# A change to a kernel

A Trainium2 kernel in raw Bass. Each change is traced through the code before it is run; then its result is given, and at the end why.

## The inputs

From the reference program:

~~~python
D_MODEL = 1024
BATCH = 1
SEQ = 256
DEPTH = 2
N_MEM = 256
EPS = 1e-6
MOBA_HEADS = 8
MOBA_HEAD_DIM = 64
MOBA_BLOCK = 256
MOBA_TOPK = 3
MOBA_Q_CHUNK = 64
A_WIDTH = MOBA_HEADS * MOBA_HEAD_DIM
POOL_WINDOWS = (2, 4, 8, 16)
POOL_GROUP = 128
POOL_WIDTH = POOL_GROUP * len(POOL_WINDOWS)
EV_IN = 3 * A_WIDTH + POOL_WIDTH
EV_MIX = A_WIDTH + POOL_WIDTH
SGU_GROUPS = 4
SGU_GROUP = 128
SGU_CHUNK = 128
SGU_WIDTH = SGU_GROUPS * SGU_GROUP
DN_HEADS = 4
DN_HEAD_DIM = 128
DN_WIDTH = DN_HEADS * DN_HEAD_DIM
DN_CONV = 4
DN_CHUNK = 64
OD_SPLITS = [2 * SGU_WIDTH, 2 * SGU_WIDTH + 3 * DN_WIDTH,
             2 * SGU_WIDTH + 4 * DN_WIDTH, 2 * SGU_WIDTH + 4 * DN_WIDTH + DN_HEADS]
OD_IN = 2 * SGU_WIDTH + 4 * DN_WIDTH + 2 * DN_HEADS
OD_MIX = SGU_WIDTH + DN_WIDTH
XATTN_HEADS = 4
XATTN_HEAD_DIM = D_MODEL // XATTN_HEADS
D_FF = 256 * ((8 * D_MODEL // 3 + 255) // 256)
FFN_CONV = 3
N_EVEN = (DEPTH + 1) // 2
N_ODD = DEPTH // 2
RET_HEADS = 4
RET_DK = 256
NSA_HD = 64
def setup_inputs(seed=0):
    out = dict(first_inputs(seed))
    for name, value in second_inputs(seed + 1).items():
        if name != "x":
            out[name + "_2"] = value
    return out
def setup_inputs(seed=0):
    import zlib
    import numpy as np
    out = dict(_drawn_inputs(seed))
    spreads = {}
    factors = {'mem_norm': 8.0,
     'norm_xattn': 8.0,
     'sgu_ln_g': 8.0,
     'sgu_ln_b': 8.0,
     'sgu_b': 6.03,
     'dn_norm_g': 6.533,
     'norm_mix_g_2': 5.153,
     'cmp_pos_k_2': 8.0,
     'cmp_pos_v_2': 8.0,
     'norm_ffn_g_2': 5.214,
     'norm_final_g_2': 5.466}
    for name, (base, spread) in spreads.items():
        noise = np.random.default_rng([zlib.crc32(name.encode()), seed]).standard_normal(out[name].shape)
        drawn = base * np.exp(spread * noise) if base else spread * noise
        out[name] = __import__('jax').numpy.asarray(drawn.astype(out[name].dtype))
    for name, factor in factors.items():
        out[name] = (out[name] * factor).astype(out[name].dtype)
    return out
~~~

## The kernel

This version passes the check below. Parts that the changes do not touch are left out, as marked.

~~~python
from contextlib import ExitStack
import math
import numpy as np
import concourse.bass as bass
from concourse import mybir
F32 = mybir.dt.float32
F32R = mybir.dt.float32r
ALU = mybir.AluOpType
ACT = mybir.ActivationFunctionType
AX = mybir.AxisListType
P = 128
SEQ = 256
TT = SEQ // P
D = 1024
KT = D // P
# ... lines 16 to 21 stand in the diff
SGU_G = 4
DN_HEADS, DN_CHUNK, DN_CONV = 4, 64, 4
D_FF = 2816
FF_UNITS = D_FF // 256
FF_TILES = D_FF // P
DOWN_UNITS = (FF_TILES + 3) // 4
RET_HEADS, RET_DV = 4, 512
NSA_HEADS, NSA_GROUPS, NSA_HD = 16, 2, 64
CMP_LEN, CMP_STRIDE = 32, 16
N_CMP = (SEQ - CMP_LEN) // CMP_STRIDE + 1
BUCKETS = 32
CMP_SEEN = (P - CMP_LEN) // CMP_STRIDE + 1
CMP_SHIFT = P // CMP_STRIDE
CMP_TILES = [(0, n) for n in range(CMP_SEEN)] + [(1, n) for n in range(CMP_SHIFT)]
assert N_CMP == CMP_SHIFT + CMP_SEEN
RING = 2
UNIT = 4096
PIECE = 512
PIECES = UNIT // PIECE
REGION = 23300
HIDDEN_AT = 8384
HELD = 4
VALUES = 304
Q_R, K_R, V_R, G_R, Q_N, KV_N, GATE_N, M_A, M_B = 0, 1024, 2048, 4096, 6144, 7168, 7936, 7984, 9008
def rows_of_vectors():
    spec = [("norm_mix", 16), ("mem_norm", 8), ("ffn_conv", 264), ("norm_xattn", 16), ("norm_ffn", 16),
            ("norm_mix_g_2", 16), ("norm_ffn_g_2", 16), ("pool_scale", 4), ("sgu_b", 4),
            ("dn_conv", 48), ("cmp_pos_k_2", 32), ("cmp_pos_v_2", 32), ("final_norm", 8)]
    at, table = 0, {}
    for name, n in spec:
        table[name] = (at, n)
        at += n
    return table, at
def constants():
    i = np.arange(P)
    tok = np.arange(SEQ)
    c = {}
    c["ident"] = np.eye(P, dtype=np.float32)
# ... lines 60 to 79 left out
    end = np.arange(N_CMP) * CMP_STRIDE + CMP_LEN - 1
# ... lines 81 to 85 left out
    bucket = np.where(dist < 0, BUCKETS, np.where(dist < 16, dist, np.minimum(large, BUCKETS - 1)))
# ... lines 87 to 120 left out
        self.full, self.empty = full, empty
# ... lines 122 to 130 left out
    def wait_full(self, eng, key):
        b, n = self.uses[key]
        eng.wait_ge(self.full[b], n + 1)
# ... lines 134 to 138 left out
        self.sem, self.names, self.marked = sem, names, 0
# ... lines 140 to 143 left out
    def after(self, name, i=0):
        return self.sem, i * len(self.names) + self.names.index(name) + 1
def build(nc, I, consts, out):
    ctx = ExitStack()
    with ctx:
        def sb(name, shape, dtype=F32):
            return ctx.enter_context(nc.sbuf_tensor(name, shape, dtype))
        def sem(name):
            return ctx.enter_context(nc.semaphore(name))
# ... lines 153 to 164 left out
        cmpbias = sb("cmpbias", [P, TT, N_CMP, NSA_HEADS])
        rel = sb("rel", [BUCKETS + 1, NSA_HEADS])
# ... lines 167 to 173 left out
        h_stats = sb("h_stats", [P, 4, 6])
# ... lines 175 to 177 left out
        nothing = sb("nothing", [P, P + PIECE], F32R)
# ... lines 179 to 247 left out
        bias, o = at(0, NSA_HEADS, 384)
        c_decay, o = at(o, RET_HEADS, 384)
        c_cos, o = at(o, SEQ)
        c_sin, o = at(o, SEQ)
        c_cmp, o = at(o, TT, N_CMP)
        c_fold, o = at(o, 32)
        assert o <= HIDDEN_AT
        a2 = HIDDEN_AT
        r_qT, o = at(a2, KT, SEQ)
        r_kT, o = at(o, KT, SEQ)
        r_v, o = at(o, RET_HEADS, TT, RET_DV)
        r_g, o = at(o, TT, 2048)
        R_decay, o = at(o, RET_HEADS, 384)
        assert o <= REGION, o
        n_qT, o = at(a2 + 2048, KT, SEQ)
        y_ret, _ = at(a2, TT, D)
        n_ks, o = at(o, NSA_GROUPS, SEQ)
        n_kw, o = at(o, NSA_GROUPS, SEQ)
        n_vs, o = at(o, TT, NSA_GROUPS, NSA_HD)
        n_vw, o = at(o, TT, NSA_GROUPS, NSA_HD)
        n_kc, o = at(o, NSA_GROUPS, 16)
        n_vc, o = at(o, 2, NSA_GROUPS, P)
        n_pc, o = at(o, TT, NSA_HEADS, 32)
        n_pcT, o = at(o, 4, SEQ)
        n_gate, o = at(o, TT, 48)
        n_w2, o = at(o, 2, 2, NSA_HD)
        n_hT, o = at(o, 2, 2, 32)
        n_s, o = at(o, 2, 2 * NSA_HEADS)
        assert o <= REGION, o
        parts = hidden[:, :, :, :].rearrange("p a b c -> p (a b c)")[:, 0:32 * SEQ].rearrange("p (k n) -> p k n", n=SEQ)
        rt_lo, rt_hi = parts[:, 0:16, :], parts[:, 16:32, :]
        n_x = [E[:, 2 + j, :].rearrange("p (l c) -> p l c", l=16) for j in range(2)]
        n_hid = [E[:, j, 0:256] for j in range(2)]
        g_hi, g_lo = f_hi, f_lo
        assert a2 <= HIDDEN_AT
        o = HIDDEN_AT + 2 * FF_TILES * SEQ
        g_s = []
        for _ in range(2):
            v, o = at(o, 2, SEQ)
            g_s.append(v)
        d_sq = d_mixT
# ... lines 289 to 294 stand in the diff
        bank = [ctx.enter_context(nc.psum_tensor(f"bank{b}", [P, 512], F32)) for b in range(8)]
        full = [sem(f"bank_full{b}") for b in range(8)]
        empty = [sem(f"bank_empty{b}") for b in range(8)]
        landed = [[sem(f"half{j}_landed{s}") for j in range(2)] for s in range(RING)]
        unit_read = sem("unit_read")
        w_hi_ready = sem("w_hi_ready")
        w_lo_ready = sem("w_lo_ready")
        piece_started = sem("piece_started")
        rt_hi_ready = sem("rt_hi_ready")
        mixed_hi_ready = sem("mixed_hi_ready")
        mem_split = sem("mem_split")
        x_hi_ready = sem("x_hi_ready")
        ident_loaded = sem("ident_loaded")
        first_rows = sem("first_rows")
        nothing_ready = sem("nothing_ready")
        first_quarter = sem("first_quarter")
        final_square = sem("final_square")
        out_done = sem("out_done")
        gained = sem("gained")
        x_second = sem("x_second")
        row_loads = sem("row_loads")
        table_loads = sem("table_loads")
        x_loads = sem("x_loads")
        mem_loads = sem("mem_loads")
        const_loads = sem("const_loads")
        params_loaded = sem("params_loaded")
# ... lines 321 to 326 stand in the diff
        ms_ready = sem("mean_square_ready")
        rstd_ready = sem("rstd_ready")
        xn_ready = sem("xn_ready")
        xs_ready = sem("xs_ready")
        ff_scaled = sem("ff_scaled")
        vec_ready = sem("vec_ready")
        zero_ready = sem("zero_ready")
        max_ready = sem("max_ready")
        exp_ready = sem("exp_ready")
        p_ready = sem("p_ready")
        ff_in = sem("ff_in")
        ff_conv = sem("ff_conv")
        ff_act = sem("ff_act")
        ff_h = sem("ff_h")
        sgu = sem("sgu_rstd")
        sgu_stats = sem("sgu_stats")
        dn_act = sem("dn_act_steps")
        dn_dve = sem("dn_dve_steps")
        dn_pool = sem("dn_pool_steps")
        rotated = sem("rotated")
        gn_var = sem("gn_variance")
        gn_rstd = sem("gn_rstd")
        gn_out = sem("gn_out")
        nsa_dve = sem("nsa_dve_steps")
        nsa_act = sem("nsa_act_steps")
        stored = sem("stored")
        units = []
        BY_COLUMN_HALVES = {f"{L}up{j}" for L in range(4) for j in range(FF_UNITS)}
        def unit(lst, name, halves):
            lst.append((name, [half if isinstance(half, list) else [half] for half in halves]))
        def column_half(s, j):
            return ring[:, s, j * 2048:(j + 1) * 2048].rearrange("p (k n) -> p k n", k=KT)
        def cols(lst, name, w, c0, width, by_columns=False):
            v = lambda s: ring[:, s, 0:KT * width].rearrange("p (k n) -> p k n", k=KT)
            src = w[:, c0:c0 + width].rearrange("(k p) n -> p k n", p=P)
            if by_columns:
                BY_COLUMN_HALVES.add(name)
                unit(lst, name, [(lambda s, j=j: column_half(s, j), src[:, :, j * 256:(j + 1) * 256]) for j in range(2)])
# ... lines 365 to 397 left out
        for i in range(2):
# ... lines 399 to 416 left out
            BY_COLUMN_HALVES.add(f"{L}kk")
# ... lines 418 to 529 left out
        B = Banks(full, empty)
# ... lines 531 to 541 left out
        xs_table = xs[0:NSA_HEADS, 0, 0:3 * P]
        scratch = nc.dram_tensor("distance_table", (P, NSA_HEADS, 3 * P), F32, kind="Internal").ap()
# ... lines 544 to 552 left out
        def causal_block1():
            return [Pair(("A", m), m, m, n_exp=m, bias=(c_causal, c_causal), gates=None,
# ... lines 555 to 557 left out
                         half=m % 2, first=True, last=True, o_key=("AO", m // 2), o_first=m % 2 == 0, o_last=m % 2 == 1,
# ... lines 559 to 565 left out
        def nsa_heads(i):
            out = []
            gates = n_gate.rearrange("p t (a g) -> p a t g", g=3)
            for m in range(NSA_HEADS // 2):
                for b, (kk, vv) in enumerate(((n_ks, n_vs), (n_kw, n_vw))):
                    g, n = m // 4, 2 * m + b
                    out.append(Pair(("N", i, n), 12 + 16 * i + n, n, n_exp=4 + 16 * i + n,
# ... lines 573 to 576 left out
                                    half=m % 2, first=b == 0, last=b == 1, o_key=("NO", i, m // 2),
# ... lines 578 to 582 left out
        def _(pe):
# ... lines 584 to 608 left out
            def split_channel_major(name, x_hi, x_lo, key=None, second_half=None, before_last=None):
                b0 = 2 * (index[name] % 2)
                for p in range(PIECES):
# ... lines 612 to 616 left out
                    if open_bank and name in AFTER_NORM:
                        mm(bank[b][:, :], nothing[:, 0:P], nothing[:, P:P + PIECE], start=True, stop=False)
# ... lines 619 to 754 left out
            def heads(hs, first=0, behind=None):
                n = len(hs)
                for step in range(first, n + 3):
# ... lines 758 to 761 left out
                    if step == first and behind:
# ... lines 763 to 783 left out
            def values(pair):
# ... lines 785 to 788 left out
                first = kw["first"]
# ... lines 790 to 792 left out
                if kw["extra"] is not None:
                    a = 2 * kw["extra"]
                    mm(bank[b][:, c:c + SEQ], n_vc[:, a % 4 // 2, a // 8, :], n_pcT[:, a // 4, :], start=True, stop=False)
                    first = False
                for par in range(2):
                    B.wait_emptied(pe, (pair.key, "T", par))
                for j in range(2):
                    for par in range(2):
                        pt = turned[:, pair.pt0 + par, :]
                        m = mm(bank[b][HALVES[par], c + j * P:c + SEQ], kw["v"](par, j), pt[:, SEQ * j:SEQ * j + SEQ - j * P],
                               start=first and j == 0, stop=kw["last"] and j == 1)
# ... lines 804 to 849 left out
            for _ in range(WARM):
                mm(bank[0][:, :], nothing[:, 0:P], nothing[:, P:P + PIECE], start=True, stop=True)
# ... lines 852 to 870 left out
                turn_h(f"{L}x", 0)
                channel_major(f"{L}xkv1", (mem_hi, mem_lo))
                turn_h(f"{L}x", 1)
                for j in range(2, 4):
                    token_major(f"{L}xkv{j}", (mem_hi, mem_lo))
                spread_rstd(f"{L}x")
                channel_major(f"{L}xq0", x_parts, key=f"{L}x")
                def early_scores():
                    for n in ("xkv0", "xkv1", "xq0"):
                        for q in range(2):
                            B.wait_emptied(pe, (f"{L}{n}", q))
                    for hd in cross_heads(L)[:2]:
                        scores_cross(hd)
                channel_major(f"{L}xq1", x_parts, second_half=early_scores)
                heads_cross(L, cross_heads(L))
                key = f"{L}f"
                token_major(f"{L}xo0", x_parts, made=lambda k: ("XO", L, k // 2))
                token_major(f"{L}xo1", x_parts, after=lambda: turn_h(key, 0))
            def ffn(L, h_hi, h_lo):
                key = f"{L}f"
                channel_major(f"{L}up0", x_parts, key=key, second_half=lambda: turn_h(key, 1),
                              before_last=lambda: spread_rstd(key))
                for j in range(1, FF_UNITS):
                    channel_major(f"{L}up{j}", x_parts)
                def ready(u):
                    pe.wait_ge(ff_h, L * FF_UNITS + min(2 * (u + 1), FF_UNITS))
                def first_half():
                    if L < 3:
                        turn_h(f"{L + 1}m", 0)
                rows_projection(f"{L}down", DOWN_UNITS, h_hi, h_lo, FF_TILES, ready, first_half)
            B.wait_emptied(pe, ("vec", 0))
            channel_major("eq", x_parts, key="0m", second_half=turn_x)
            spread_rstd("0m")
            channel_major("ek", x_parts)
            token_major("ev", x_parts, after=turn_rows)
            turn_memory()
            pe.wait_ge(zero_ready, 1)
            pe.wait_ge(table_loads, 48)
# ... lines 909 to 918 stand in the diff
                    B.wait_emptied(pe, ("eq", q))
                    B.wait_emptied(pe, ("ek", q))
                for pair in causal_block1()[:EARLY]:
                    scores(pair)
            token_major("ep", x_parts, after=early_heads)
            for t in range(TT):
                B.wait_emptied(pe, ("ev", "t", t))
            def pooled():
                for t in range(TT):
                    B.wait_emptied(pe, ("ep", "t", t))
                pe.wait_ge(const_loads, CONST_LOADS * 16)
                for g in range(4):
                    if g % 2 == 0:
                        B.take(pe, ("pooled", g // 2), 2 + g // 2)
                    for s in range(TT):
                        m = mm(bank[2 + g // 2][:, (g % 2) * SEQ:(g % 2 + 1) * SEQ], e_p[:, s, g * P:(g + 1) * P], c_pool[:, g, s, :],
                               start=s == 0, stop=s == 1)
                    if g % 2:
                        m.then_inc(full[2 + g // 2], 1)
            heads(causal_block1(), first=EARLY, behind=pooled)
            for q in range(2):
                B.wait_emptied(pe, ("pooled", q))
                B.take(pe, ("poolout", q), 2 + q)
                for g in (2 * q, 2 * q + 1):
                    m = mm(bank[2 + q][:, (g % 2) * SEQ:(g % 2 + 1) * SEQ], e_poolw[:, g, :], e_pooled[:, g, :], start=True, stop=True)
                m.then_inc(full[2 + q], 1)
            token_major("0mix0", x_parts, made=lambda k: ("AO", k // 2) if k < 4 else ("poolout", k // 2 - 2))
            token_major("0mix1", x_parts)
            cross(0)
            ffn(0, f_hi, f_lo)
            def token_major_heads(n, c0, b0):
                for t in range(TT):
                    B.take(pe, (n, t), b0 + t)
                    for a in range(4):
                        m = tr(bank[b0 + t][:, a * P:(a + 1) * P], d_cv[:, c0 + a, t * P:(t + 1) * P], ident[:, :])
                    m.then_inc(full[b0 + t], 1)
            def key_products(n, c0, b0):
                for t in range(TT):
# ... lines 957 to 1115 left out
            for i in range(2):
# ... lines 1117 to 1183 left out
                def compressed():
# ... lines 1185 to 1191 left out
                    for g in range(2):
                        for c in range(2):
                            m = mm(bank[5][0:N_CMP, g * NSA_HD:(g + 1) * NSA_HD], n_hT[:, 1, c, g * N_CMP:(g + 1) * N_CMP], n_w2[:, 1, c, :],
                                   start=c == 0, stop=c == 1)
                    m.then_inc(full[5], 1)
                def compressed_scores():
# ... lines 1198 to 1203 left out
                    for t in range(TT):
                        for m_ in range(NSA_HEADS // 2):
                            for par in range(2):
                                at_ = (t * 8 + m_) * N_CMP
                                m = mm(bank[6 + par][:, at_:at_ + N_CMP], n_qT[HALVES[par], m_, t * P:(t + 1) * P],
                                       n_kc[HALVES[par], m_ // 4, 0:N_CMP], start=True, stop=True)
# ... lines 1210 to 1233 left out
                heads(nsa_heads(i), first=EARLY)
# ... lines 1235 to 1249 left out
        def _(sp):
# ... lines 1251 to 1261 left out
            def load_table():
                for j, name in enumerate(("bucket", "bucket_rev")):
                    c = CONST[name][0]
                    sp.dma_start(onehot[j][0:BUCKETS + 1, :], consts[0:BUCKETS + 1, c:c + 512]).then_inc(table_loads, 16)
                sp.dma_start(rel[0:BUCKETS, :], I["rel_bias_2"]).then_inc(table_loads, 16)
# ... lines 1267 to 1302 left out
        def _(pool):
# ... lines 1304 to 1307 left out
            nc.gpsimd.memset(rel[BUCKETS:BUCKETS + 1, :], -FAR).then_inc(zero_ready, 1)
# ... lines 1309 to 1319 left out
            def remainders(*names, first=0, end=None):
                for name in names:
                    for p in range(first, end or pieces(name)):
                        pool.wait_ge(w_hi_ready, first_piece[name] + (p + 1))
                        src, view = piece_of(name, index[name] % RING, p)
                        tt(view(w_lo), src, view(w_hi), ALU.subtract).then_inc(w_lo_ready, 1)
# ... lines 1326 to 1337 left out
            for q in range(2):
                m = tt(mem_lo[:, 4 * q:4 * q + 4, :], memT[:, 4 * q:4 * q + 4, :], mem_hi[:, 4 * q:4 * q + 4, :], ALU.subtract)
# ... lines 1340 to 1353 left out
            ts(mv[:, 0:2, 1], mv[:, 0:2, 1], EPS, None, ALU.add)
            pool.drain()
            tt(mv[:, 0:2, 1], mv[:, 0:2, 1], half[:, 0:2], ALU.pow).then_inc(*sgu_pool.mark("rstd"))
            remainders("odg", first=HELD - 1)
# ... lines 1358 to 1375 left out
            for t in range(TT):
                pool.wait_ge(*DA.after(f"osq{t}"))
                w = np.s_[:, 22, 4 * t:4 * t + 4]
                ts(small[w], small[w], 1.0 / P, EPS, ALU.mult, ALU.add)
                pool.drain()
                tt(small[w], small[w], half[:, 0:4], ALU.pow).then_inc(*DP.mark(f"orstd{t}"))
            remainders("1mix0", first=HELD)
# ... lines 1383 to 1386 left out
            for i in range(2):
# ... lines 1388 to 1398 left out
                for a, following in enumerate((f"{L}gr1", f"{L}gr2", f"{L}gr3", f"{L}ma0")):
# ... lines 1400 to 1402 left out
                    remainders(following, first=HELD - 1)
# ... lines 1404 to 1412 left out
        def _(act):
            A = nc.scalar.activation
            def copy(o, i_, **kw):
                return A(o, i_, ACT.Copy, **kw)
            def round_weights(name, first=0, end=None, read=None):
# ... lines 1418 to 1421 left out
                for p in range(first, end or pieces(name)):
# ... lines 1423 to 1433 left out
                    copy(view(w_hi), src).then_inc(w_hi_ready, 1)
            def mixed_high(*name):
                for t in range(TT):
                    for q in range(2):
                        B.wait_full(act, (*name, t, q))
                        copy(x_hi[:, 4 * q:4 * q + 4, t * P:(t + 1) * P],
                             bank[4 + 2 * t + q][:, :].rearrange("p (a b) -> p a b", a=4)).then_inc(mixed_hi_ready, 1)
            def high_x(key, ks):
                z, g = NORMS.index(key), gains(key)
                for k in ks:
                    half_key, src = turned_bank(key, k)
                    B.wait_full(act, half_key)
                    copy(x_hi[:, k, :], src, scale=g(k)).then_inc(x_hi_ready, 1)
            def high_mix(L, ks):
                for k in ks:
                    B.wait_full(act, ("mixT2", L, k))
                    copy(x_hi[:, k, :], bank[4 + k % 4][:, 0:SEQ]).then_inc(mixed_hi_ready, 1)
# ... lines 1451 to 1458 left out
            def heads(hs, first=0):
                n = len(hs)
                for step in range(n + 2):
                    if first <= step - 1 < n:
# ... lines 1463 to 1472 left out
            def probabilities(pair):
                for par in range(2):
                    B.wait_full(act, (pair.key, "T", par))
                    copy(turned[:, pair.pt0 + par, :], bank[6 * par][:, 0:384]).then_inc(empty[6 * par], 1)
# ... lines 1477 to 1492 left out
            def probabilities_cross(hd):
                B.wait_full(act, (hd.key, "T"))
                b = B.uses[(hd.key, "T")][0]
                copy(turned_cross[:, hd.at % 2, :], bank[b][:, :]).then_inc(empty[b], 1)
            def evacuate(key, dst, **kw):
                b = B.uses[key][0]
                B.wait_full(act, key)
                n = int(np.prod(dst.shape[1:]))
                src = bank[b][:, 0:n]
                if len(dst.shape) == 3:
                    src = src.rearrange("p (a b) -> p a b", a=dst.shape[1])
                f = kw.pop("func", ACT.Copy)
                A(dst, src, f, **kw).then_inc(empty[b], 1)
            def row_loads_of(name):
                r0, count = ROWS[name]
                src, done = vector_rows(I[name]), 0
                while done < count:
                    r = r0 + done
                    k = min(count - done, P - r % P)
                    yield i_rows[r % P:r % P + k, r // P, :], src[done:done + k, :]
                    done += k
            later_rows = [load for name in ROWS if name != "norm_mix" for load in row_loads_of(name)]
            assert len(later_rows) == ROW_LOADS
            (dst, src), = row_loads_of("norm_mix")
            act.dma_start(dst, src).then_inc(first_rows, 16)
            act.wait_ge(ident_loaded, 16)
            copy(PT[:, 0:1], ident[:, 0:1])
            round_weights("eq", 0, 1)
            B.wait_emptied(act, ("vec", 0))
            high_x("0m", (0, 1))
            round_weights("eq", 1, 2)
            high_x("0m", (2, 3))
            round_weights("eq", 2, 5)
            high_x("0m", (4, 5, 6, 7))
            round_weights("eq", 5)
            for p in range(PIECES):
                round_weights("ek", p, p + 1)
                for dst, src in later_rows[2 * p:2 * p + 2]:
                    act.dma_start(dst, src).then_inc(row_loads, 16)
            round_weights("ev")
            B.wait_full(act, "table")
            copy(xs_table, bank[4][0:NSA_HEADS, 0:3 * P]).then_inc(empty[4], 1)
            B.wait_emptied(act, "table")
# ... lines 1536 to 1546 stand in the diff
            heads(causal_block1(), first=EARLY)
            for j in range(2):
                round_weights(f"0mix{j}")
            def cross(L):
                round_weights(f"{L}xkv0")
                for j in range(2):
                    round_weights(f"{L}xkv{j + 1}")
                    high_x(f"{L}x", range(4 * j, 4 * j + 4))
                    for q in range(2):
                        evacuate((f"{L}xkv{j}", q), x_kT[:, 4 * j + 2 * q:4 * j + 2 * q + 2, :])
                for j in range(2):
                    round_weights(f"{L}xkv3" if j == 0 else f"{L}xq0")
                    for t in range(TT):
                        evacuate((f"{L}xkv{j + 2}", "t", t), x_v[:, t, j * 512:(j + 1) * 512])
                round_weights(f"{L}xq1")
                heads_cross(cross_heads(L))
                for j in range(2):
                    round_weights(f"{L}xo{j}")
            def ffn_conv(L):
                first_unit(f"{L}up0", f"{L}f")
                r0 = ROWS["ffn_conv"][0] + L * 3 * 2 * FF_TILES + 2 * 2 * FF_TILES
                def last_tap(j, q):
                    n = L * FF_UNITS + j
                    key = (f"{L}up{j}", q)
                    b = B.uses[key][0]
                    act.wait_ge(ff_scaled, 2 * n + q + 1)
                    if q == 0 and n >= 2:
                        act.wait_ge(ff_h, n - 1)
                    for c in range(2):
                        row = r0 + q * FF_TILES + 2 * j + c
                        m = copy(f_y[j % 2][:, 2 * q + c, :], bank[b][:, c * SEQ:(c + 1) * SEQ], scale=vecs[:, row:row + 1])
                    m.then_inc(ff_in, 1)
                def silu(j):
                    act.wait_ge(ff_conv, L * FF_UNITS + j + 1)
                    A(bank[4 + j % 2][:, :], f_y[j % 2][:, 0:2, :].rearrange("p a b -> p (a b)"), ACT.Silu).then_inc(ff_act, 1)
                for j in range(FF_UNITS):
                    following = f"{L}up{j + 1}" if j + 1 < FF_UNITS else f"{L}down0"
                    if j == 0:
# ... lines 1585 to 1602 left out
            def load_block2(part):
# ... lines 1604 to 1610 left out
                elif part <= BIAS_LOADS:
                    n, a = (part - 1) // 4, (part - 1) % 4 * 4
                    src = bass.AP(scratch.tensor, (255, 127, 255)[n] + a * 3 * P, [[NSA_HEADS * 3 * P - 1, P], [3 * P, 4], [1, P]])
# ... lines 1614 to 1621 left out
            def last_tap(j):
                act.wait_ge(*DV.after(f"scaled{j}"))
                for c in range(4 * j, 4 * j + 4):
                    b = B.uses[(("odq", "odk", "odv")[j], c % 4 // 2)][0]
                    m = copy(d_cv[:, c, :], bank[b][:, c % 2 * SEQ:(c % 2 + 1) * SEQ], scale=vecs[:, r_conv + c:r_conv + c + 1])
# ... lines 1627 to 1659 left out
            copy(small[:, 6:8, :].rearrange("p a b -> p (a b)"), bank[5][:, 0:16])
# ... lines 1661 to 1688 left out
            def high_dmix(ks):
                for k in ks:
                    B.wait_full(act, ("dmixT", k))
                    b = B.uses[("dmixT", k)][0]
                    copy(x_hi[:, k, :], bank[b][:, 0:SEQ]).then_inc(mixed_hi_ready, 1)
# ... lines 1694 to 1713 left out
            for i in range(2):
# ... lines 1715 to 1723 left out
                def retention_high(a):
                    for t in range(TT):
                        B.wait_full(act, ("rT", L, a, t))
                        copy(rt_hi[:, 4 * a:4 * a + 4, t * P:(t + 1) * P],
# ... lines 1728 to 1757 left out
                def hidden_copy(j):
                    B.wait_full(act, ("hid", L, j))
                    copy(n_hid[j], bank[6][:, 0:256]).then_inc(empty[6], 1)
# ... lines 1761 to 1768 left out
                act.wait_ge(zero_ready, i + 2)
                B.wait_full(act, ("kc", L))
                for par in range(2):
                    for g in range(2):
                        m = copy(n_kc[HALVES[par], g, 0:N_CMP], bank[4][0:NSA_HD, g * N_CMP:(g + 1) * N_CMP])
                m.then_inc(empty[4], 1)
                B.wait_full(act, ("vc", L))
                for r in range(4):
                    m = copy(n_vc[32 * r:32 * r + N_CMP, r // 2, :, r % 2 * 64:r % 2 * 64 + 64], bank[5][0:N_CMP, 0:P].rearrange("p (a b) -> p a b", a=2))
# ... lines 1778 to 1785 left out
                A(n_pc[:, :, :, 0:N_CMP].rearrange("p t a n -> p (t a) n"), n_pc[:, :, :, 0:N_CMP].rearrange("p t a n -> p (t a) n"),
                  ACT.Exp).then_inc(*NA.mark("exp"))
                round_weights(f"{L}mb1", 0, HELD - 1)
                for t in range(TT):
                    b = B.uses[(f"{L}vv", "t", t)][0]
                    B.wait_full(act, (f"{L}vv", "t", t))
                    for c0, dst in ((0, n_vs), (P, n_vw)):
                        copy(dst[:, t, :, :], bank[b][:, c0:c0 + P].rearrange("p (a b) -> p a b", a=2), scale=rstd[:, t:t + 1])
# ... lines 1794 to 1801 left out
                heads(nsa_heads(i), first=EARLY)
# ... lines 1803 to 1835 left out
            for t in range(TT):
                copy(xs[:, t, 0:512], xs[:, t, 0:512], scale=rstd[:, t:t + 1]).then_inc(out_done, 1)
# ... lines 1838 to 1841 left out
        def _(dve):
# ... lines 1843 to 1848 left out
            def mean_square(src, dst):
# ... lines 1850 to 1858 left out
                stt(dst, h_mv[:, :, 1], EPS, dst, ALU.add, ALU.add).then_inc(ms_ready, 1)
            def add_half(key, n):
                for t, k in enumerate(before_norm(key)[n]):
# ... lines 1862 to 1864 left out
                    tt(v, bank[b][:, :], v, ALU.add).then_inc(empty[b], 1)
            def low_x(key, ks):
                z, g = NORMS.index(key), gains(key)
                for k in ks:
                    half_key, src = turned_bank(key, k)
                    dve.wait_ge(x_hi_ready, KT * z + k + 1)
                    stt(x_lo[:, k, :], src, g(k), x_hi[:, k, :], ALU.mult, ALU.subtract).then_inc(empty[4 + k % 4], 1)
# ... lines 1872 to 1882 left out
            def whole_x():
                for q in range(4):
                    v = np.s_[:, 2 * q:2 * q + 2, :]
                    m = tt(xnT[v], x_hi[v], x_lo[v], ALU.add)
                m.then_inc(xn_ready, 1)
            def evacuate_split(key, where):
# ... lines 1889 to 1894 left out
                tt(lo, src, hi, ALU.subtract).then_inc(empty[b], 1)
            def split_memory():
# ... lines 1897 to 1900 left out
                for q in range(2):
                    m = tt(mem_lo[:, 4 * q:4 * q + 4, :], memT[:, 4 * q:4 * q + 4, :], mem_hi[:, 4 * q:4 * q + 4, :], ALU.subtract)
                m.then_inc(mem_split, 1)
            def evacuate_turned(*name, i=0):
                for t in range(TT):
                    for q in range(2):
# ... lines 1907 to 1909 left out
                        tt(x_lo[v], bank[4 + 2 * t + q][:, :].rearrange("p (a b) -> p a b", a=4), x_hi[v],
                           ALU.subtract).then_inc(empty[4 + 2 * t + q], 1)
            def finish():
                dve.wait_ge(gain_loads, 32)
                halves_ = [np.s_[:, t, n * 512:(n + 1) * 512] for n in range(2) for t in range(TT)]
                def add_last(n):
                    for t in range(TT):
# ... lines 1917 to 1919 left out
                        tt(h[v], bank[b][:, :], h[v], ALU.add).then_inc(empty[b], 1)
# ... lines 1921 to 1930 left out
                tt(ms[:, :], ms[:, :], h_mv[:, :, 1], ALU.add)
                drain()
                ts(ms[:, :], ms[:, :], 0.5, EPS, ALU.mult, ALU.add)
                drain()
                dve.wait_ge(final_square, 1)
                tt(ms[:, :], ms[:, :], ms2[:, :], ALU.add).then_inc(ms_ready, 1)
# ... lines 1937 to 1948 left out
            def maxima(pair):
                for par in range(2):
                    r, b = pair.e0 + par, pair.s_banks[par]
                    B.wait_full(dve, (pair.key, "S", par))
                    for t, lo, hi in ((0, 0, P), (1, P, 384)):
                        m = nc.vector.tensor_tensor_reduce(E[:, r, lo:hi], bank[b][:, lo:hi], pair.kw["bias"][par][:, lo:hi], -1.0, 3e38,
                                                           ALU.add, ALU.min, nmax[:, r, t:t + 1])
# ... lines 1956 to 1984 left out
                drain()
                for t in range(TT):
                    m = ts(E[:, r, t * SEQ:(t + 1) * SEQ], E[:, r, t * SEQ:(t + 1) * SEQ], coef[:, r, t:t + 1], None, ALU.mult)
                m.then_inc(p_ready, 1)
            def evacuate(key, dst):
                b = B.uses[key][0]
                B.wait_full(dve, key)
                src = bank[b][:, 0:int(np.prod(dst.shape[1:]))]
                if len(dst.shape) == 3:
                    src = src.rearrange("p (a b) -> p a b", a=dst.shape[1])
                nc.vector.tensor_copy(dst, src).then_inc(empty[b], 1)
            nc.vector.memset(nothing[:, :].bitcast(F32), 0.0).then_inc(nothing_ready, 1)
            nc.vector.memset(cmpbias[:, 0, CMP_SEEN:N_CMP, :].rearrange("p b c -> p (b c)"), -FAR)
            B.wait_full(dve, ("vec", 0))
            def evacuate_scaled(key, dst, scale=1.0):
                b = B.uses[key][0]
                B.wait_full(dve, key)
                stt(dst, bank[b][:, :].rearrange("p (a b) -> p a b", a=2), scale, two(R_b[:, :]), ALU.mult, ALU.mult).then_inc(empty[b], 1)
            nc.vector.tensor_copy(vecs[:, 0:EARLY_ROWS], bank[3][:, 0:EARLY_ROWS]).then_inc(empty[3], 1)
            drain()
            low_x("0m", range(KT))
            dve.wait_ge(x_loads, 16)
            dve.wait_ge(x_second, 16)
            mean_square(h, ms[:, :])
            spread_rstd("0m")
            for q in range(2):
                evacuate_scaled(("eq", q), e_qT[:, 2 * q:2 * q + 2, :], A_DIM ** -0.5)
            dve.wait_ge(mem_loads, 16)
            mean_square(i_mem, ms2[:, :])
            dve.wait_ge(rstd_ready, RMS.index("mem") + 1)
            for t in range(TT):
                ts(xs[:, t, :], i_mem[:, t, :], rstd2[:, t:t + 1], None, ALU.mult).then_inc(xs_ready, 1)
            for q in range(2):
                evacuate_scaled(("ek", q), e_kT[:, 2 * q:2 * q + 2, :])
            B.wait_full(dve, ("vec", 1))
            nc.vector.tensor_copy(vecs[:, EARLY_ROWS:N_ROWS], bank[2][:, EARLY_ROWS:N_ROWS]).then_inc(empty[2], 1)
            drain()
# ... lines 2022 to 2027 stand in the diff
                ts(e_v[:, t, :], bank[b][:, :], rstd[:, t:t + 1], None, ALU.mult).then_inc(empty[b], 1)
            r0 = ROWS["mem_norm"][0]
            for t in range(TT):
                for q in range(2):
                    B.wait_full(dve, ("mem", "xT", t, q))
# ... lines 2033 to 2038 stand in the diff
                maxima(pair)
            scale(early[0])
            for t in range(TT):
                B.wait_full(dve, ("ep", "t", t))
                b = B.uses[("ep", "t", t)][0]
                ts(e_p[:, t, :], bank[b][:, :], rstd[:, t:t + 1], None, ALU.mult).then_inc(empty[b], 1)
            third = causal_block1()[EARLY]
            maxima(third)
            scale(early[1])
            for q in range(2):
                evacuate(("pooled", q), e_pooled[:, 2 * q:2 * q + 2, :])
            def store_mixed(hd):
                if hd.kw["o_last"]:
                    q = hd.kw["o_key"][-1]
                    evacuate_split(hd.kw["o_key"], np.s_[:, 2 * q:2 * q + 2, :])
            heads(causal_block1(), store_mixed, made=EARLY + 1)
            for q in range(2):
                B.wait_full(dve, ("poolout", q))
                b = B.uses[("poolout", q)][0]
                r0 = ROWS["pool_scale"][0] + 2 * q
                tt(mixT[:, 4 + 2 * q:6 + 2 * q, :], bank[b][:, :].rearrange("p (a b) -> p a b", a=2),
                   spread(vecs[:, r0:r0 + 2], SEQ), ALU.mult)
                drain()
                v = np.s_[:, 4 + 2 * q:6 + 2 * q, :]
                nc.vector.tensor_copy(x_hi[v], mixT[v])
                drain()
                tt(x_lo[v], mixT[v], x_hi[v], ALU.subtract).then_inc(empty[b], 1)
            def cross(L):
                key = f"{L}x"
                add_half(key, 0)
                add_half(key, 1)
                low_x(key, range(4))
                drain()
                mean_square(h, ms[:, :])
                low_x(key, range(4, KT))
                spread_rstd(key)
                for j in range(2):
# ... lines 2076 to 2088 left out
            def scale_wide(name, cs):
# ... lines 2090 to 2095 left out
                for c in cs:
                    b = B.uses[(name, c)][0]
                    m = tt(bank[b][:, 0:SEQ], bank[b][:, 0:SEQ], E[:, c, 0:SEQ], ALU.add)
                m.then_inc(ff_scaled, 1)
            def split_hidden(v, hi, lo, j):
# ... lines 2101 to 2103 left out
                tt(lo[:, 2 * j:2 * j + 2, :], v, hi[:, 2 * j:2 * j + 2, :], ALU.subtract).then_inc(ff_h, 1)
            def ffn_conv(L):
# ... lines 2106 to 2108 left out
                def earlier_taps(j, q):
                    b, y = B.uses[(f"{L}up{j}", q)][0], f_y[j % 2]
                    dve.wait_ge(ff_in, 2 * (L * FF_UNITS + j) + q + 1)
                    for tap in (1, 0):
# ... lines 2113 to 2115 left out
                        for c in range(2):
                            row = r0 + tap * 2 * FF_TILES + q * FF_TILES + 2 * j + c
                            m = stt(y[:, 2 * q + c, late:], bank[b][:, c * SEQ:(c + 1) * SEQ - late], vecs[:, row:row + 1],
                                    y[:, 2 * q + c, late:], ALU.mult, ALU.add)
# ... lines 2120 to 2142 left out
            def convolution(j):
# ... lines 2144 to 2151 left out
                for tap in range(DN_CONV - 2, -1, -1):
                    late = DN_CONV - 1 - tap
                    for c in range(4 * j, 4 * j + 4):
                        b = B.uses[(("odq", "odk", "odv")[j], c % 4 // 2)][0]
                        m = stt(d_cv[:, c, late:], bank[b][:, c % 2 * SEQ:(c % 2 + 1) * SEQ - late], tap_weight(tap, c),
                                d_cv[:, c, late:], ALU.mult, ALU.add)
# ... lines 2158 to 2166 left out
            for t in range(TT):
                m = stt(small[:, 0, 4 * t:4 * t + 4], bank[4][:, 8 * t + 4:8 * t + 8], rstd[:, t:t + 1], dn_row[:, 0, :], ALU.mult, ALU.add)
# ... lines 2169 to 2178 left out
            stt(small[:, 4, :], small[:, 0, :], 0.0, small[:, 3, :], ALU.max, ALU.add)
# ... lines 2180 to 2183 left out
            ts(small[:, 20:22, :].rearrange("p a b -> p (a b)"), bank[4][:, 0:16], EPS, None, ALU.add).then_inc(empty[4], 1)
# ... lines 2185 to 2188 left out
            tt(S(12), S(6), S(11), ALU.subtract)
            stt(S(13), S(6), math.log(P ** -0.5), S(10), ALU.add, ALU.add)
            tt(S(14), S(6), S(11), ALU.add)
            tt(S(17), S(7), S(6), ALU.subtract)
# ... lines 2193 to 2196 left out
            tt(S(17), S(17), S(11), ALU.add)
# ... lines 2198 to 2209 left out
            shift(d_A, "rowa", c_dmask, ALU.add, "shift_a")
# ... lines 2211 to 2218 left out
            shift(d_QK, "rowb", c_dmask_t, ALU.subtract, "shift_b")
# ... lines 2220 to 2227 left out
            for t in range(TT):
                ts(d_zv[:, t, :], d_zv[:, t, :], mv[:, t, 0:1], mv[:, t, 1:2], ALU.subtract, ALU.mult)
            for v, op in ((d_lng, ALU.mult), (d_lnb, ALU.add)):
# ... lines 2231 to 2248 left out
            for t in range(TT):
                w = np.s_[:, 4 * t:4 * t + 4, :]
                B.wait_full(dve, ("X", 0, t))
                tt(d_U[w], eye, bank[4 + t][:, :].rearrange("p (a b) -> p a b", a=4), ALU.subtract).then_inc(empty[4 + t], 1)
                tt(d_T[w], eye, d_B[w], ALU.subtract).then_inc(*DV.mark(f"T0{t}"))
# ... lines 2254 to 2261 left out
            def low_dmix(ks):
                for k in ks:
                    b = B.uses[("dmixT", k)][0]
                    dve.wait_ge(mixed_hi_ready, k + 1)
                    tt(x_lo[:, k, :], bank[b][:, 0:SEQ], x_hi[:, k, :], ALU.subtract).then_inc(empty[b], 1)
# ... lines 2267 to 2269 left out
            for t in range(TT):
                B.wait_full(dve, ("sgu", t))
                for g in range(SGU_G):
                    m = stt(xs[:, t, g * P:(g + 1) * P], bank[6 + t][:, g * P:(g + 1) * P], vecs[:, b0 + g:b0 + g + 1],
                            d_zu[:, t, g * P:(g + 1) * P], ALU.add, ALU.mult)
                m.then_inc(empty[6 + t], 1)
            drain()
            for v in range(1, 6):
                for t in range(TT):
                    for n, dst, b in (("YT", d_U, t), ("Y", d_T, 6 + t))[0:1 if v == 5 else 2]:
                        B.wait_full(dve, (n, v, t))
                        w = dst[:, 4 * t:4 * t + 4, :]
                        tt(w, w, bank[b][:, :].rearrange("p (a b) -> p a b", a=4), ALU.subtract).then_inc(empty[b], 1)
# ... lines 2283 to 2297 left out
            for c in range(1, 4):
# ... lines 2299 to 2302 left out
                tt(d_vn[lo:hi, e, :], d_u[lo:hi, 4 * t:4 * t + 4, :].rearrange("p a b -> p (a b)"), bank[4][lo:hi, :],
                   ALU.subtract).then_inc(empty[4], 1)
                if c < 3:
                    B.wait_full(dve, ("kv", c))
                    for a in range(4):
                        m = stt(d_state[:, a, :], d_state[:, a, :], small[:, 8 + e, 4 * t + a:4 * t + a + 1], bank[7][:, a * P:(a + 1) * P],
                                ALU.mult, ALU.add)
# ... lines 2310 to 2316 left out
                tt(o, bank[6][lo:hi, :], o, ALU.add).then_inc(empty[6], 1)
# ... lines 2318 to 2336 left out
            for i in range(2):
# ... lines 2338 to 2340 left out
                for r in range(8):
# ... lines 2342 to 2353 left out
                    tt(dst[:, 0, :], xc[:, 0, :], xsn[:, 1, :], ALU.subtract)
                    tt(dst[:, 1, :], xc[:, 1, :], xsn[:, 0, :], ALU.add).then_inc(rotated, 1)
# ... lines 2356 to 2369 left out
                def retention_low(a):
                    for t in range(TT):
# ... lines 2372 to 2374 left out
                        tt(rt_lo[where], bank[4 + t][:, :].rearrange("p (a b) -> p a b", a=4), rt_hi[where],
                           ALU.subtract).then_inc(empty[4 + t], 1)
                for a in range(RET_HEADS):
# ... lines 2378 to 2385 left out
                    ts(mv[:, 2 * a:2 * a + 2, 1], mv[:, 2 * a:2 * a + 2, 1], GN_EPS, None, ALU.add).then_inc(gn_var, 1)
                    dve.wait_ge(gn_rstd, i * RET_HEADS + a + 1)
                    for t, r, b, o in tiles:
                        if a >= 2:
                            B.wait_emptied(dve, ("rT", L, a - 2, t))
                        ts(o, bank[b][:, :], mv[:, r, 0:1], mv[:, r, 1:2], ALU.subtract, ALU.mult).then_inc(empty[b], 1)
# ... lines 2392 to 2401 left out
                m.then_inc(zero_ready, 1)
# ... lines 2403 to 2411 left out
                for j in range(2):
                    for g in range(NSA_GROUPS):
                        src = bank[b][64 * g:64 * g + 64, j * SEQ:(j + 1) * SEQ].rearrange("p (a l u) -> p u l a", a=16, u=2)
                        r_ = R_b[64 * g:64 * g + 64, :].rearrange("p (a l u) -> p u l a", a=16, u=2)
                        for par in range(2):
                            for late in range(2):
                                m = tt(n_x[j][64 * par:64 * par + 64, 8 * late:8 * late + 8, g * N_CMP:(g + 1) * N_CMP],
                                       src[:, par, :, late:late + N_CMP], r_[:, par, :, late:late + N_CMP], ALU.mult)
                m.then_inc(empty[b], 1)
                drain()
                for j, n in enumerate(("cmp_pos_k_2", "cmp_pos_v_2")):
                    r0 = ROWS[n][0]
                    pos = vecs[:, i * 16 + r0:i * 16 + r0 + 16]
                    tt(n_x[j][:, :, 0:2 * N_CMP], n_x[j][:, :, 0:2 * N_CMP], spread(pos, 2 * N_CMP), ALU.add)
                    m = nc.vector.memset(n_x[j][:, :, 2 * N_CMP:32], 0.0)
# ... lines 2427 to 2439 left out
                pc = n_pc[:, :, :, 0:N_CMP]
                for par in range(2):
                    B.wait_full(dve, ("cs", L, par))
                    for t in range(TT):
                        B_t = cmpbias[:, t, :, par::2].rearrange("p n a -> p a n")
                        s = bank[6 + par][:, t * 120:(t + 1) * 120].rearrange("p (a n) -> p a n", a=8)
                        m = tt(pc[:, t, par::2, :], s, B_t, ALU.add)
# ... lines 2447 to 2451 left out
                tt(flat, flat, spread(n_s[:, 0, :], N_CMP), ALU.subtract).then_inc(*ND.mark("cz"))
                dve.wait_ge(*NA.after("exp", i))
                for t in range(TT):
                    tt(pc[:, t], pc[:, t], c_cmp[:, t:t + 1, :].broadcast_to([P, NSA_HEADS, N_CMP]), ALU.mult)
                drain()
                nc.vector.tensor_reduce(n_s[:, 0, :], flat, AX.X, ALU.add)
# ... lines 2458 to 2466 left out
                tt(flat, flat, spread(n_s[:, 0, :], N_CMP), ALU.mult).then_inc(*ND.mark("pc"))
                dve.wait_ge(bias_loads, BIAS_LOADS * 16)
                heads(nsa_heads(i), store_mixed)
                def low_mix(n):
                    for k in range(4 * n, 4 * n + 4):
                        dve.wait_ge(mixed_hi_ready, 8 + 8 * i + k + 1)
                        tt(x_lo[:, k, :], bank[4 + k % 4][:, 0:SEQ], x_hi[:, k, :], ALU.subtract).then_inc(empty[4 + k % 4], 1)
                for n in range(2):
# ... lines 2475 to 2482 left out
                    for t in range(TT):
                        b = B.uses[(f"{L}onsa{n}", "t", t)][0]
                        tt(xs[:, t, n * 512:(n + 1) * 512], bank[b][:, :], y_ret[:, t, n * 512:(n + 1) * 512],
                           ALU.add).then_inc(empty[b], 1)
# ... lines 2487 to 2489 left out
                for j in range(FF_UNITS):
                    if f"{L}up{j}" in WIDE:
# ... lines 2492 to 2503 left out
                        for c in range(2):
                            tt(g_lo[:, 2 * j + c, :], products[c][:, 0:SEQ], g_hi[:, 2 * j + c, :],
                               ALU.subtract).then_inc(empty[B.uses[(f"{L}up{j}", 2 + c)][0]], 1)
# ... lines 2507 to 2520 left out
                    tt(g_lo[:, 2 * j:2 * j + 2, :], v, g_hi[:, 2 * j:2 * j + 2, :], ALU.subtract).then_inc(empty[b], 1)
# ... lines 2522 to 2551 left out
~~~

## The check

Each version is built for the chip and then run in the instruction-level simulator with its race detector on. The run must end, and the outputs must be finite and agree with the reference within bounds. A version can fail by a data race, a semaphore race, a deadlock, NaN or inf, wrong values, a read of memory that it has not written, or a refusal by the build. The simulator fills memory that was never written with NaN and refuses most reads of bytes that still belong to an earlier tile. The race detector takes semaphore waits and drains, with what follows from them, as order. Queue order serves between TensorE's matmuls and transposes, except in the row-tile case below; on another engine it does not order a compute instruction's write after an earlier compute instruction's read, whatever the distance. It also counts as data races, when nothing orders them, two engines on one PSUM bank and 32-partition quadrant, reads included; two matmuls from different row tiles of one tiling mode into one bank and quadrant; and two Pool instructions in which different Q7 cores both read or both write the same 16 partitions, the cores being counted from each operand's start partition. A wait on an engine's compute instruction covers its earlier compute instructions. Most reads of SBUF or PSUM bytes last written under another tensor's name are refused, padding included.

## Change 1, to the kernel above

~~~diff
--- before.py
+++ after.py
@@ -16,6 +16,7 @@
 EPS = 1e-6
 GN_EPS = 1e-5
 FAR = 1e30
+CMP_FAR = 2.0 ** 50
 A_HEADS, A_DIM = 8, 64
 X_HEADS, X_DIM = 4, 256
 POOL_WINDOWS = (2, 4, 8, 16)
@@ -289,6 +290,8 @@
         d_vn = d_cv[:, 8:12, :].rearrange("p a b -> p (a b)").rearrange("p (e n) -> p e n", e=2)
         d_wT, d_u = d_B, d_T
         onehot = [E[:, 0, :], E[:, 1, :]]
+        onehot_r = nothing[0:BUCKETS + 1, 0:512]
+        rel_r = nothing[0:BUCKETS + 1, 512:512 + 2 * NSA_HEADS]
         gain_row = xnT[:, 0:4, :].rearrange("p a b -> p (a b)")
         turned = PT[:, :].rearrange("p (a n) -> p a n", n=384)
         turned_cross = PT[:, 0:1024].rearrange("p (a n) -> p a n", n=512)
@@ -321,6 +324,7 @@
         bias_loads = sem("bias_loads")
         gain_loads = sem("gain_loads")
         table_saved = sem("table_saved")
+        table_split = sem("table_split")
         block2_loads = sem("block2_loads")
         layer_loads = sem("layer_loads")
         h_done = sem("h_done")
@@ -909,10 +913,10 @@
             B.take(pe, "table", 4)
             mm(bank[4][0:NSA_HEADS, :], rel[:, :], onehot[1][0:BUCKETS + 1, :], start=True, stop=True).then_inc(full[4], 1)
             B.take(pe, "cmpbias", 5)
+            pe.wait_ge(table_split, 1)
             for c, (t, n) in enumerate(CMP_TILES):
                 x = 256 + t * P - (CMP_STRIDE * n + CMP_LEN - 1)
-                m = mm(bank[5][:, c * NSA_HEADS:(c + 1) * NSA_HEADS],
-                       onehot[0][0:BUCKETS + 1, x:x + P], rel[:, :], start=True, stop=True)
+                m = mm(bank[5][:, c * 2 * NSA_HEADS:(c + 1) * 2 * NSA_HEADS], onehot_r[:, x:x + P], rel_r, start=True, stop=True)
             m.then_inc(full[5], 1)
             def early_heads():
                 for q in range(2):
@@ -1536,11 +1540,6 @@
             act.dma_start(scratch.rearrange("q a x -> a q x"),
                           xs_table.unsqueeze(1).broadcast_to([NSA_HEADS, P, 3 * P])).then_inc(table_saved, 16)
             round_weights("ep", 0, HELD)
-            B.wait_full(act, "cmpbias")
-            first = CMP_SEEN * NSA_HEADS
-            copy(cmpbias[:, 0, 0:CMP_SEEN, :].rearrange("p b c -> p (b c)"), bank[5][:, 0:first])
-            copy(cmpbias[:, 1, 0:CMP_SHIFT, :].rearrange("p b c -> p (b c)"), bank[5][:, first:len(CMP_TILES) * NSA_HEADS])
-            copy(cmpbias[:, 1, CMP_SHIFT:N_CMP, :].rearrange("p b c -> p (b c)"), bank[5][:, 0:first]).then_inc(empty[5], 1)
             round_weights("ep", HELD)
             for pair in causal_block1()[:EARLY]:
                 exps(pair)
@@ -2022,6 +2021,15 @@
             r0 = ROWS["final_norm"][0]
             r1 = ROWS["norm_mix_g_2"][0]
             tt(g_both[:, :], vecs[:, r0:r0 + KT], vecs[:, r1:r1 + KT], ALU.mult)
+            dve.wait_ge(table_loads, 48)
+            dve.wait_ge(zero_ready, 1)
+            nc.vector.tensor_copy(onehot_r, onehot[0][0:BUCKETS + 1, :])
+            nc.vector.tensor_copy(rel_r[:, 0:NSA_HEADS], rel[:, :])
+            drain()
+            tt(rel_r[:, NSA_HEADS:2 * NSA_HEADS], rel[:, :], rel_r[:, 0:NSA_HEADS], ALU.subtract)
+            drain()
+            nc.vector.memset(rel_r[BUCKETS:BUCKETS + 1, 0:NSA_HEADS].bitcast(F32), -CMP_FAR)
+            nc.vector.memset(rel_r[BUCKETS:BUCKETS + 1, NSA_HEADS:2 * NSA_HEADS].bitcast(F32), 0.0).then_inc(table_split, 1)
             for t in range(TT):
                 B.wait_full(dve, ("ev", "t", t))
                 b = B.uses[("ev", "t", t)][0]
@@ -2033,6 +2041,17 @@
                     b = 4 + 2 * t + q
                     tt(memT[:, 4 * q:4 * q + 4, t * P:(t + 1) * P], bank[b][:, :].rearrange("p (a b) -> p a b", a=4),
                        spread(vecs[:, r0 + 4 * q:r0 + 4 * q + 4], P), ALU.mult).then_inc(empty[b], 1)
+            B.wait_full(dve, "cmpbias")
+            parts_of = bank[5][:, 0:len(CMP_TILES) * 2 * NSA_HEADS].rearrange("p (b s c) -> p b s c", s=2, c=NSA_HEADS)
+            places = [(cmpbias[:, 0, 0:CMP_SEEN, :], parts_of[:, 0:CMP_SEEN]),
+                      (cmpbias[:, 1, 0:CMP_SHIFT, :], parts_of[:, CMP_SEEN:]),
+                      (cmpbias[:, 1, CMP_SHIFT:N_CMP, :], parts_of[:, 0:CMP_SEEN])]
+            for dst, src in places:
+                nc.vector.tensor_copy(dst, src[:, :, 0, :])
+            drain()
+            for dst, src in places:
+                m = tt(dst, dst, src[:, :, 1, :], ALU.add)
+            m.then_inc(empty[5], 1)
             dve.wait_ge(const_loads, CONST_LOADS * 16)
             early = causal_block1()[:EARLY]
             for pair in early:
~~~

### Trace

1. Hunks in diff order.
   - `CMP_FAR = 2.0 ** 50` is new.
   - `onehot_r` and `rel_r` are views of `nothing`, columns 0:512 and 512:544, partitions 0:33.
   - Semaphore `table_split` is new.
   - PE: a wait on `table_split`, then 15 products 32 columns wide in bank 5 instead of 16.
   - ACT: three copies out of bank 5, the wait on `cmpbias` and its `empty[5]` increment are removed.
   - DVE: two waits, two copies, one subtraction and two memsets on the views.
   - DVE: a wait on `cmpbias`, three copies and three adds into `cmpbias`, with `empty[5]`.

2. Shapes. `nothing` is `[P, P + PIECE]`, 640 columns of F32R, and 512 + 32 = 544 fits. CMP_SEEN = (128-32)//16+1 = 7 and CMP_SHIFT = 8, so there are 15 tiles. 15 * 32 = 480 columns is under the bank's 512. First trip (0,0): x = 256-31 = 225. (0,6): x = 129. (1,0): x = 353, ending at 481. (1,7): x = 241. All lie inside 512.

3. Operands. Both matmul operands are now F32R views with 33 partitions. `tensor_copy` into the views and the subtraction write that dtype. The two memsets go through `.bitcast(F32)`, as `nothing`'s own does; -2^50 and 0 are exact at any reduced mantissa. Partition 32 starts a quadrant. The inputs of the subtraction both start at partition 0.

4. Order between the DVE instructions. Copy, `drain()`, subtraction reading the first half, `drain()`, then the memsets over row 32. The row-32 subtraction sees -1e30 minus its rounding, which is finite, and is overwritten with 0. The increment is on the last memset, and a wait on it covers the earlier writes. `rel` row 32 comes from Pool with `zero_ready`, rows 0:32 and `onehot` from the loads; `wait_ge(table_loads, 48)` and `wait_ge(zero_ready, 1)` cover both.

5. Does the new wait close a cycle? PE order is `turn_rows`, `turn_memory`, table, bank 5, `table_split`. DVE reaches the split after ("vec", 1), which comes from `turn_rows`, before the wait in PE's stream. The split needs no table or cmpbias product. Bank 4 for the table needs `memT`'s evacuation, which is after the split on DVE and does not wait for the table. DVE's `B.wait_full(dve, "cmpbias")` follows that evacuation. The chain runs forward: split, `memT`, table, cmpbias. No cycle.

6. Bank 5 afterwards. One increment of `empty[5]` is removed from ACT and one put on DVE, on the last add; the count is unchanged. The adds take one PSUM input and one SBUF input. The Trainium skill's PSUM page allows at most one tensor input from PSUM for a VectorE instruction, so this is legal. The copies and adds are separated by `drain()`.

7. Coverage of `cmpbias`: [0, 0:7], [1, 0:8], [1, 8:15], and [0, 7:15] by the early memset. Every place is written, all by DVE. Its printed reader, `B_t`, is on DVE too. The masked places that the products fill get -2^50 where they had -1e30; a fully masked row is multiplied by `c_cmp` later, so the smaller magnitude does not matter there. High plus low keeps the bias close to fp32.

8. Does ACT lose a wait it needs? It loses the wait on bank 5 only. The following `exps(pair)` works on the causal heads; no printed line there reads `cmpbias`. Closed.

9. Who else reads `nothing`? Its first content is `nc.vector.memset(nothing[:, :].bitcast(F32), 0.0)`. The WARM products read it at the start, and `split_channel_major` has `mm(bank[b][:, :], nothing[:, 0:P], nothing[:, P:P + PIECE], start=True, stop=False)`, under `open_bank and name in AFTER_NORM`. Can the new writes race with those reads? DVE writes after ("vec", 1) became full, and that wait covers PE's earlier reads of WARM and of "eq". Later reads follow PE's own wait on `table_split`. No race.

10. What do the later reads yield? Nothing puts the zeros back: the last writes to the views are the two memsets, and row 32 keeps -2^50. In the `bucket` table, columns below 256 hold negative distances by the x formula, so row 32 is 1 there. The stationary operand, columns 0:128, is therefore 1 in row 32. The moving operand, columns 128:640, is 1 in row 32 for bank columns 0:128, and -2^50 for bank columns 512-128 = 384 to 399. The product, formerly 0, is 1 in the first 128 columns and about -1.1e15 in 16 columns, on all 128 partitions.

11. Is that product kept? It has `start=True, stop=False`: it opens the group that the projection's own products continue, whereas WARM, whose result is dropped, has `stop=True`. By the Trainium skill's PSUM page, a product without the first flag adds where the bit is set, and this opening product sets every bit of the bank. The real products' start flags are in lines left out, as is the content of AFTER_NORM. If the first real product also starts, it clears the bits and the garbage goes for its columns; otherwise the garbage stays in the projection. The printed flags favour the second reading. The guard names projections behind norms; printed candidates are `0up0` and those of later layers, all after the split.

12. Finite or not? A query near -1e15 gives scores near 1e15 or above, and a softmax that subtracts its maximum stays finite. An up projection near 1e15 can grow by products to about 1e30, whose squares could overflow in `mean_square`, depending on unseen details. Wrong values are the firmer outcome.

13. Weighing. Shapes, waits, bank ownership and dtypes of the new path close. The remaining fault is the reuse of `nothing`, whose zeros the opening products need after the split. It depends on hidden start flags, but on every schedule it acts alike. The forecast is finite wrong output, with a pass possible if the opening product is discarded.

Verdict before the run: it gives wrong values (chance of passing: 36 in 100).

### Result

The version produced NaN or inf.

~~~text
NonfiniteError: h_stats has 72 nonfinite elements, 4.6875%
~~~

## Trying a fix

Step 10 found it: `nothing` keeps -2^50 and the table after the split. The 72 nonfinite `h_stats` elements fit a polluted opening product that survives, likely overflowing as step 12 describes. The zeros must return once the `cmpbias` products finish; reusing `nothing` needs no extra space.

~~~diff
--- before.py
+++ after.py
@@ -2043,4 +2043,5 @@
                        spread(vecs[:, r0 + 4 * q:r0 + 4 * q + 4], P), ALU.mult).then_inc(empty[b], 1)
             B.wait_full(dve, "cmpbias")
+            nc.vector.memset(nothing[0:BUCKETS + 1, 0:512 + 2 * NSA_HEADS].bitcast(F32), 0.0)
             parts_of = bank[5][:, 0:len(CMP_TILES) * 2 * NSA_HEADS].rearrange("p (b s c) -> p b s c", s=2, c=NSA_HEADS)
             places = [(cmpbias[:, 0, 0:CMP_SEEN, :], parts_of[:, 0:CMP_SEEN]),
~~~

The wait on `cmpbias` orders the memset after every product that reads the views. PE's `pooled` waits for ("ep", "t", t) emptied, which DVE increments after the memset, before any printed later opening product. No count or space changes, and the memset covers exactly both views. A race or accuracy fault in the new bias path, hidden by the nonfinite stop, is the remaining risk; its waits and drains appear complete. Chance of passing: 86 in 100.

The patched version passed the check.

The pass confirms that clearing the views before later opening products is enough; the patched version was not run on a chip. The overflow's path remains unproven and rests on left-out lines. "The zeros must return" is too strong: the product needs only one zero operand, so keeping columns 0:128 clear would also serve. The patch cures the fault, keeps the whole change, adds one memset and no wait; no other printed place needs mending.

## Why change 1 failed

The deciding rule is arithmetic from the code: the bank-opening product is sure to be zero only while one operand is zero. Before the change, one early memset zeroed both, and no printed line wrote `nothing` again. The path to infinity is likely, not shown: two up-projection factors near 1e15 multiply, and `mean_square` squares the result. A chip would be harmed too, since products without the first flag add onto what the opening product left.

The trace in hindsight. Steps 10 and 11 reached the cause. Step 12 went wrong in ranking: it wrote that "squares could overflow in `mean_square`", then called wrong values "the firmer outcome". It did not square its own 1e30: 1e60 is far beyond fp32's 3.4e38, and the square of anything above about 1.8e19 overflows. Step 13 took the same ranking over when it forecast "finite wrong output". The printed `ACT.Silu` on one half of each up unit pointed to two large factors multiplied before a later `mean_square`, though the lines between are left out.

Step 11 left open whether the first real product starts afresh. The printed `stop=False`, against `stop=True` in the WARM product, argued for accumulation, as step 11 itself noted. The failure, and the pass of the patched version once the zeros were back, agree with it. The chance of 36 was therefore too generous.

The trace named no second fault, and the patched version showed none.

To carry over. When a change stores data in a buffer kept as zeros, find every later reader of it and check that what the reader needs as zero is zero again by then; for a product, one zero operand is enough if the other is written and finite. If a stray value survives, follow its size through the later products and squares against fp32's range before forecasting finite output.
